# A change to a kernel

A Trainium2 kernel in raw Bass. Each change is traced through the code before it is run; then its result is given, and at the end why.

## The inputs

From the reference program:

~~~python
D_MODEL = 1024
BATCH = 1
SEQ = 512
DEPTH = 1
HEAD_DIM = 64
D_MIX = D_MODEL
GDN_HEADS = (D_MIX // 2) // HEAD_DIM
GDN_WIDTH = GDN_HEADS * HEAD_DIM
SWA_Q_HEADS = (D_MIX - GDN_WIDTH) // HEAD_DIM
SWA_KV_HEADS = 2
SWA_GROUP = SWA_Q_HEADS // SWA_KV_HEADS
SWA_WIDTH = SWA_Q_HEADS * HEAD_DIM
SWA_KV_WIDTH = SWA_KV_HEADS * HEAD_DIM
WINDOW = 128
CONV_WIDTH = 4
CHUNK = 64
D_FF = ((8 * D_MODEL // 3 + 255) // 256) * 256
PROJ_WIDTH = 4 * GDN_WIDTH + 2 * GDN_HEADS + SWA_WIDTH + 2 * SWA_KV_WIDTH
EPS = 1e-6
N_META = 16
N_BRANCH = 4
POOL_WINDOWS = (2, 4, 8, 16)
POOL_GROUP = 64
POOL_W = POOL_GROUP * 4
MLA_HEADS = 8
QK_NOPE = 64
QK_ROPE = 32
V_DIM = 64
Q_RANK = 256
KV_RANK = 128
ROPE_THETA = 10000.0
MLA_W = MLA_HEADS * V_DIM
Q_BLOCK = 128
CONF_W = 256
CONF_K = 31
SC_W = 256
SC_K = 3
IN_W = sum(IN_SPLITS)
_drawn_inputs = setup_inputs
def setup_inputs(seed=0):
    out = dict(first_inputs(seed))
    for name, value in second_inputs(seed + 1).items():
        if name != "x":
            out[name + "_2"] = value
    return out
def setup_inputs(seed=0):
    import zlib
    import numpy as np
    out = dict(_drawn_inputs(seed))
    spreads = {}
    factors = {'q_norm_w': 3.929,
     'k_norm_w': 4.373,
     'gate_bias_2': 8.0,
     'pool_scale_2': 19.297,
     'q_norm_g_2': 8.0,
     'kv_norm_g_2': 8.0,
     'conf_dw_b_2': 6.435,
     'conf_ln_g_2': 23.499,
     'conf_ln_b_2': 50.204,
     'sinks': 4.001}
    for name, (base, spread) in spreads.items():
        noise = np.random.default_rng([zlib.crc32(name.encode()), seed]).standard_normal(out[name].shape)
        drawn = base * np.exp(spread * noise) if base else spread * noise
        out[name] = __import__('jax').numpy.asarray(drawn.astype(out[name].dtype))
    for name, factor in factors.items():
        out[name] = (out[name] * factor).astype(out[name].dtype)
    return out
~~~

## The kernel

This version passes the check below. Parts that the changes do not touch are left out, as marked.

~~~python
from contextlib import ExitStack
import numpy as np
import concourse.bass as bass
from concourse import mybir
F32 = mybir.dt.float32
F32R = mybir.dt.float32r
ALU = mybir.AluOpType
ACT = mybir.ActivationFunctionType
AX = mybir.AxisListType
P = 128
D = 1024
KD = D // P
T = 512
META = 16
TM = T + META
HD = 64
GH = 8
NJ = GH // 2
CH = 64
# ... lines 20 to 38 left out
CONST_COLS = _at
CONST_FIRST = 3 * P
# ... lines 41 to 99 left out
def program(nc, a, out, known):
    ctx = ExitStack()
    counted, reached = {}, {}
    with ctx:
        sems = {}
        def sem(name):
            if name not in sems:
                sems[name] = ctx.enter_context(nc.semaphore(name))
            return sems[name]
        def signal(stage, *index):
            reached[stage] = reached.get(stage, 0) + 1
            counted[(stage,) + index] = reached[stage]
            return sem(stage), 1
        def done(stage, *index):
            return sem(stage), (known[(stage,) + index] if known else 1)
        def sb(name, width, rows=P):
            return ctx.enter_context(nc.sbuf_tensor(name, [rows, width], F32))
        banks = [ctx.enter_context(nc.psum_tensor(f"bank{i}", [P, 512], F32)) for i in range(8)]
        xT = sb("xT", KD * T)[:, :].rearrange("p (k t) -> p k t", k=KD)
        NS = 3
        PANEL = 2048
        ring = [sb(f"ring{i}", PANEL) for i in range(NS)]
        consts = sb("consts", CONST_COLS)
# ... lines 123 to 127 left out
        acc_buf = sb("acc", TM)
        tball = sb("tb", 2 * TM)
# ... lines 130 to 134 left out
        with ExitStack() as over:
            hscratch = over.enter_context(nc.sbuf_tensor("hscratch", [P, 2 * KD * TM], F32))
# ... lines 137 to 140 left out
        with ExitStack() as over:
            arena = over.enter_context(nc.sbuf_tensor("arena", [P, ARENA], F32))
# ... lines 143 to 148 left out
        ctx.enter_context(nc.sbuf_tensor("ybr_place", [P, 10 * T], F32))
# ... lines 150 to 152 left out
        def h_of(tag, s, k):
            return h_split[:, s, k, real] if tag == "3" else h_even[:, s, k, :]
# ... lines 155 to 157 left out
        ident, ones, onesbd = cst("ident"), cst("ones"), cst("onesbd")
# ... lines 159 to 162 left out
            def take(self, width, rows=P, lo=0):
                r = self.buf[lo:lo + rows, self.at:self.at + width]
                self.at += width
                assert self.at <= self.end, (self.at, self.end)
                return r
        small_cut = Cut(small)
        modT, modA1, modA2, cs = small_cut.take(48), small_cut.take(8), small_cut.take(8), small_cut.take(8)
        sinks, nega, dtb = small_cut.take(8), small_cut.take(1), small_cut.take(1)
        ssum, sroot, srstd = small_cut.take(4), small_cut.take(4), small_cut.take(4)
        hmeta = small_cut.take(8 * META)
# ... lines 173 to 180 left out
        msum = small_cut.take(2)
        epsc, eps64, eps96 = small_cut.take(1), small_cut.take(1), small_cut.take(1)
        cols = small_cut.take(128)
# ... lines 184 to 189 left out
        gates = A1.take(2 * T)
# ... lines 191 to 193 left out
        row_buf = [A1.take(T) for _ in range(2)]
        base1 = A1.at
# ... lines 196 to 205 left out
        pr = [B2.take(2 * (SINK + 1)).rearrange("p (h k) -> p h k", h=2) for _ in range(2)]
        prT = [B2.take(4 * WIN) for _ in range(2)]
        C1 = Cut(arena, 0)
# ... lines 209 to 219 stand in the diff
        factor_of = {"2": arena[:, 36 * T:37 * T]}
        def raw2(s, k):
            tile = 16 + k if s else k if k < 4 else 8 + k
            return a_buf[:, tile * T:(tile + 1) * T]
        def raw_of(tag, s, k):
            return raw2(s, k) if tag == "2" else raw3[:, s, k, real]
# ... lines 226 to 231 stand in the diff
        t1_all = G1.take(NJ * T).rearrange("p (j t) -> p j t", j=NJ)
        t2_all, ta_all = (G1.take(NJ * T).rearrange("p (j t) -> p j t", j=NJ) for _ in range(2))
        gE, gW, gA = ([by_chunk(t[:, j, :]) for j in range(NJ)] for t in (t1_all, t2_all, ta_all))
# ... lines 235 to 259 left out
        M2.at = rest2
# ... lines 261 to 263 left out
        at = base2 + 8 * T + 8 * TM + HD
# ... lines 265 to 295 left out
        fin = [O3.take(D) for _ in range(4)]
        fjunk = O3.take(512)
        panels, index_of, splits = [], {}, []
        def w_cols(w, c0, n, k0=0, kn=None):
            kn = kn or w.shape[0] // P - k0
            return w[k0 * P:(k0 + kn) * P, c0:c0 + n].rearrange("(k p) n -> p k n", p=P)
# ... lines 302 to 306 left out
        w_in, w_ada, w_out = a["w_in"][0], a["w_ada"][0], a["w_out"][0]
        w_gate, w_up, w_down = a["w_gate"][0], a["w_up"][0], a["w_down"][0]
        w_in2 = a["w_in_2"][0]
        def ada_panel(i):
            for h in range(2):
# ... lines 312 to 319 stand in the diff
                ada_panel(2 + i)
        panel("abk", KD, 168, [(0, 32, w_cols(w_in, 2048, 32)), (32, 8, w_cols(w_in, 2056, 8)),
                               (40, 128, w_cols(w_in, 2576, 128))])
        cols_panel("sv", w_in, 2704, 128)
        ada_panel(8)
        for i in range(2):
            cols_panel(f"sq{i}", w_in, 2064 + 256 * i)
        ada_panel(9)
# ... lines 328 to 331 left out
        for part, (c0, n) in enumerate(FFN_PARTS):
# ... lines 333 to 364 left out
        for half in range(2):
# ... lines 366 to 379 left out
        def W(name):
            i = index_of[name]
            _, kn, width, _ = panels[i]
            return ring[i % NS][:, 0:kn * width].rearrange("p (k n) -> p k n", k=kn)
# ... lines 384 to 387 left out
        def loaded(name):
            return sem(f"loaded{index_of[name] % NS}"), loaded_at[name]
        place, uses, held, turn = {}, [0] * 8, set(), [0]
        def open_tile(pe, *key, hold=False):
            while turn[0] % 8 in held:
                turn[0] += 1
            b = turn[0] % 8
            turn[0] += 1
            place[key] = b, uses[b] + 1
            uses[b] += 1
            if hold:
                held.add(b)
            if uses[b] > 1:
                pe.wait_ge(sem(f"bank{b}_read"), uses[b] - 1)
            return banks[b]
        def let_go(*key):
            held.discard(place[key][0])
        def fill(*key):
            return sem(f"bank{place[key][0]}_filled"), 1
        def filled(*key):
            return sem(f"bank{place[key][0]}_filled"), place[key][1]
        def read(*key):
            return sem(f"bank{place[key][0]}_read"), 1
        def copied(*key):
            return sem(f"bank{place[key][0]}_read"), place[key][1]
        def bank(*key):
            return banks[place[key][0]]
        def arrived(name, n=1):
            return sem("ld_" + name), 16 * n
# ... lines 417 to 419 left out
        def early_gate(i):
# ... lines 421 to 424 left out
            at = passing.index((m, b))
# ... lines 426 to 435 left out
        def splitter(eng, whole, rest):
            at = [0]
            def step(half=None):
# ... lines 439 to 447 left out
                if whole:
                    if i >= 2 and half != 1:
                        eng.wait_ge(*used(splits[i - 2]))
                    eng.wait_ge(*loaded(name))
# ... lines 452 to 461 left out
        def _(pe):
            mm, tr = nc.tensor.matmul, nc.tensor.transpose
            def project(key, name, c0, m, rhs, n, release=False, between={}):
# ... lines 465 to 468 left out
                for k in range(kn):
# ... lines 470 to 474 left out
                    for work, *index in between.get(k, ()):
# ... lines 476 to 478 left out
            def norm_stats(tag):
                o = open_tile(pe, "sum" + tag)
                pe.wait_ge(*done("sqsum" + tag, KD - 2))
                for b in range(4):
                    mm(o[:, b:b + 1], sacc[:, b * P:(b + 1) * P], ones[:, 0:1], start=True, stop=False)
                    if b == 0:
                        pe.wait_ge(*done("xsq" + tag, KD - 1))
                    last = mm(o[:, b:b + 1], hsq[1][:, b * P:(b + 1) * P], ones[:, 0:1], start=False, stop=True)
                last.then_inc(*fill("sum" + tag))
            def norm_spread(tag, dg):
                o = open_tile(pe, "spread" + tag)
                pe.wait_ge(*done("diag" + tag))
# ... lines 491 to 541 stand in the diff
                pe.wait_ge(*done("w_lo", name))
                hi, lo = split_of(name)
                for at, k in enumerate(order):
                    pe.wait_ge(*chunk_ready(k))
                    for o, (key, c0, n, rhs) in zip(outs, parts):
                        for i, (w, s) in enumerate(((hi, 0), (hi, 1), (lo, 0))):
                            last = mm(o[:, 0:n], w[:, k, c0:c0 + P], rhs(s, k), start=at + i == 0,
                                      stop=at == len(order) - 1 and i == 2)
                        if at == len(order) - 1:
                            last.then_inc(*fill(*key))
                    for work, *index in between.get(k, ()):
                        work(*index)
                last_tile_of[name] = parts[-1][0]
            def h_ready(tag):
                return lambda k: done("h" + tag, k)
            pick = cst("pick").rearrange("p (w j c) -> p w j c", w=2, j=NJ)
            length_tile = [None]
            def head_lengths(m):
                if m == 0:
                    length_tile[0] = open_tile(pe, "hsum", hold=True)
                    pe.wait_ge(*arrived("const_rest"))
                pe.wait_ge(*done("hsq", m))
                last = mm(length_tile[0][0:40, :], pick[:, m // 4, m % 4, :], hsq[m % 2], start=m == 0, stop=m == 7)
                last.then_inc(*(fill("hsum") if m == 7 else signal("hsum_step", m)))
                if m == 7:
# ... lines 567 to 573 stand in the diff
                    head_lengths(m - 4)
                if m >= 5 and m % 2 == 1:
                    ada((m - 5) // 2 + 4)
            project(("ab",), "abk", 0, P, hx, T)
            project(("sk",), "abk", 40, P, hx, T, release=True)
            project(("sv",), "sv", 0, P, hx, T, release=True)
# ... lines 580 to 582 left out
            def gate_rows(j):
# ... lines 584 to 586 left out
                for s, (r0, src) in enumerate(((0, rows_r[0]), (0, rows_r[1]), (HD, rows_r[0]))):
# ... lines 588 to 590 left out
            def gate_cols():
                for turned, (r0, r1, src) in enumerate(((0, 40, glog), (32, 72, grow))):
                    o = open_tile(pe, "cols", turned)
                    if turned == 0:
                        pe.wait_ge(*done("dve_vectors", "grows"))
# ... lines 596 to 599 left out
                    last.then_inc(*fill("cols", turned))
# ... lines 601 to 711 left out
            first, second = ([by_chunk(dd[j][:, s, :]) for j in range(NJ)] for s in range(2))
# ... lines 713 to 770 left out
            def out_at(j, n):
                at = (n % 2) * NJ * CH + j * CH
# ... lines 773 to 863 left out
            for part, (c0, n) in enumerate(FFN_PARTS):
                for i in range(c0 // 2, (c0 + n) // 2):
                    for name, key in (("g", "fg"), ("u", "fu")):
                        if i == 0 and name == "g":
                            first_tiles("g0", lambda k: done("raw2", k), [(("fg", c), P * c, T, raw2) for c in range(2)],
                                        between={1: [(norm_stats, "2")], 3: [(norm_spread, "2", diag)], 5: [(gate_shift,)]})
# ... lines 870 to 884 left out
            hx = lambda s, k: h_split[:, s, k, real]
# ... lines 886 to 897 left out
            first_tiles("cug", lambda k: done("raw3", k), [(("cgate", m, half), P * m, TM // 2, raw_all[half])
                                                           for m in range(2) for half in range(2)],
                        between={1: [(norm_stats, "3")], 3: [(norm_spread, "3", diag3)]})
# ... lines 901 to 906 left out
                o = open_tile(pe, "py", m)
# ... lines 908 to 1001 left out
                    o = open_tile(pe, "mm", i)
# ... lines 1003 to 1088 left out
            for m in range(2, KD):
                for b in range(4):
                    project(("gl", m, b), f"gl{m}{b // 2}", P * (b % 2), P, hx, T, release=b % 2 == 1,
                            between=amid_gl if (m, b) == (2, 0) else {})
# ... lines 1093 to 1104 left out
            for half in range(2):
                fo = [open_tile(pe, "fo", b, half, hold=True) for b in range(4)]
                for kp in range(2):
# ... lines 1108 to 1112 left out
                    for b in range(4):
                        for k in range(4):
                            for i, (s, w) in enumerate(((0, hi), (0, lo), (1, hi))):
                                last = mm(fo[b][:, :], mix_split[:, s, 4 * kp + k, b * P:(b + 1) * P], w[:, k, :],
                                          start=kp + k + i == 0, stop=kp == 1 and k == 3 and i == 2)
                        last.then_inc(*(fill("fo", b, half) if kp else signal("fo_part", half, b)))
                    last_tile_of[f"wo{half}{kp}"] = ("fo", 3, half)
                    if half + kp == 0:
# ... lines 1121 to 1132 stand in the diff
                        if before == "g0":
                            sp.wait_ge(*done("gate_acc", KD - 1))
                    else:
# ... lines 1136 to 1143 stand in the diff
                    for wname, nk in (branch_w[b] for b in branches_of[name[:2]]):
                        sp.dma_start(dst[:, k0:k0 + nk, :], w_cols(a[wname][0], P * int(name[2:]), P))\
                            .then_inc(sem(f"loaded{i % NS}"), 16)
                        k0 += nk
                elif name == "uq":
                    for k, c, src in parts:
                        sp.dma_start(dst[:, k, :].rearrange("p (h c) -> p h c", c=P)[:, :, c], src)\
                            .then_inc(sem(f"loaded{i % NS}"), 16)
                elif name == "ukv":
                    for k, h, src in parts:
                        sp.dma_start(dst[:, k, :].rearrange("p (h c) -> p h c", c=HD)[:, h, :], src)\
                            .then_inc(sem(f"loaded{i % NS}"), 16)
                else:
                    for c0, n, src in parts:
                        sp.dma_start(dst[:, :, c0:c0 + n], src).then_inc(sem(f"loaded{i % NS}"), 16)
            for b in range(4):
                for half in range(2):
                    c = slice(512 * half, 512 * half + 512)
                    sp.wait_ge(*done("fin", b, half))
                    sp.dma_start(out[0].rearrange("(b p) f -> b p f", p=P)[b][:, c], fin[b][:, c]).then_inc(sem("stored"), 16)
            sp.wait_ge(sem("stored"), 16 * 8)
        @block.gpsimd
        def _(pool):
# ... lines 1167 to 1171 left out
            for name, src, n in vec:
                r = V1_ROWS[name]
                pool.dma_start(rows1[r:r + n, :], src.rearrange("(r p) -> r p", p=P)).then_inc(sem("ld_rows"), 16)
            for name, src in (("gdn_norm", a["gdn_norm_w"]), ("qn", a["q_norm_w"]), ("kn", a["k_norm_w"])):
                r = V1_ROWS[name]
                for h in range(2):
                    pool.dma_start(rows1[r:r + 1, h * HD:(h + 1) * HD], src).then_inc(sem("ld_rows"), 16)
            pool.dma_start(rows2[0:48, :], a["conv_w"][0, :, 0, :].rearrange("k (m p) -> (k m) p", p=P))\
                .then_inc(sem("ld_rows"), 16)
            pool.dma_start(rows2[48:110, :], a["conf_dw_w_2"][0].rearrange("k (m p) -> (k m) p", p=P))\
                .then_inc(sem("ld_rows"), 16)
            pool.dma_start(rows2[110:116, :], a["sc_dw_w_2"][0].rearrange("k (m p) -> (k m) p", p=P))\
                .then_inc(sem("ld_rows"), 16)
            pool.dma_start(nega[0:8, :], a["a_log"][0].rearrange("(h o) -> h o", o=1)).then_inc(sem("ld_gate"), 16)
            pool.dma_start(dtb[0:8, :], a["dt_bias"][0].rearrange("(h o) -> h o", o=1)).then_inc(sem("ld_gate"), 16)
            pool.dma_start(sinks, a["sinks"].broadcast_to([P, 8])).then_inc(sem("ld_gate"), 16)
            nc.gpsimd.memset(poolw[:, :], 0.0).then_inc(*signal("poolw0"))
            pool.wait_ge(*done("poolw0"))
# ... lines 1190 to 1195 stand in the diff
                u = point - 2
                if not 0 <= u < len(SWU):
                    return
# ... lines 1199 to 1223 left out
            pool.wait_ge(*filled("ada", 9))
# ... lines 1225 to 1238 left out
            def square_sum(tag):
                for m in range(1, KD - 1):
# ... lines 1241 to 1243 left out
                    nc.gpsimd.tensor_tensor(sacc, sacc, hsq[m % 2], ALU.add).then_inc(*signal("sqsum" + tag, m))
# ... lines 1245 to 1247 left out
            pool.dma_start(rope_all, a["rope"]).then_inc(sem("ld_rope"), 16)
            for u, (i, h) in enumerate(MLU):
# ... lines 1250 to 1255 left out
                nc.gpsimd.tensor_tensor(meta_probs[i % 2][:, h * META:(h + 1) * META], v[:, 0:META],
                                        factor.broadcast_to([P, META]), ALU.mult).then_inc(*signal("mprob", u, "meta"))
                nc.gpsimd.tensor_tensor(v[:, META:n], v[:, META:n], factor.broadcast_to([P, n - META]), ALU.mult)\
                    .then_inc(*signal("mprob", u))
            pool.wait_ge(*done("m", 0))
            pool.dma_start(post[:, :], a["post_norm_g_2"].broadcast_to([P, D])).then_inc(sem("ld_post"), 16)
# ... lines 1262 to 1303 stand in the diff
                    if k:
                        act.wait_ge(*done("mod" + tag, k - 1))
                        hi_part("h" + tag, (k - 1,), h_of(tag, 0, k - 1), hpre[:, k - 1, :])
            def factor_out(tag):
                act.wait_ge(*done("xn" + tag, KD - 1))
                A(factor_of[tag], bank("spread" + tag)[:, :], ACT.Copy).then_inc(*read("spread" + tag))
# ... lines 1310 to 1318 stand in the diff
                act.wait_ge(*filled("pj", m))
                if m >= 3:
                    act.wait_ge(*done("conv", m - 3, 3))
                A(raw[m % 3][:, 3:], bank("pj", m)[:, :], ACT.Copy).then_inc(*read("pj", m))
            def conv_out(m):
                act.wait_ge(*done("conv", m, 3))
                A(qkv[:, m, :], qkv[:, m, :], ACT.Silu).then_inc(*signal("silu", m))
            act.wait_ge(*done("rawpad"))
            def head_square(m):
                if m >= 2:
                    act.wait_ge(*done("hsum_step", m - 2))
                act.wait_ge(*done("silu", m))
                A(hsq[m % 2], qkv[:, m, :], ACT.Square).then_inc(*signal("hsq", m))
# ... lines 1332 to 1337 stand in the diff
                    conv_out(m - 2)
                if 3 <= m < 11:
                    head_square(m - 3)
            act.wait_ge(*arrived("const_rest"))
# ... lines 1342 to 1346 left out
            A(row_buf[0][0:40, :], bank("hsum")[0:40, :], ACT.Sqrt, bias=epsc[0:40, :]).then_inc(*read("hsum"))
# ... lines 1348 to 1350 left out
            A(hsq[0], sk, ACT.Square).then_inc(*signal("hsq", 8))
# ... lines 1352 to 1356 left out
            A(row_buf[1], bank("sksum")[:, :], ACT.Sqrt, bias=epsc, scale=1.0 / HD).then_inc(*read("sksum"))
            act.wait_ge(*copied("ab"))
            A(gate_tmp[0][32:40, :], gate_tmp[3][32:40, :], ACT.Exp, scale=-1.0).then_inc(*signal("act_vectors", "egb"))
            act.wait_ge(*arrived("gate", 3))
            A(nega[0:8, :], nega[0:8, :], ACT.Exp).then_inc(*signal("act_vectors", "ealog"))
            act.wait_ge(*done("dve_vectors", "nabs"))
            A(gate_tmp[2][0:8, :], gate_tmp[2][0:8, :], ACT.Exp).then_inc(*signal("act_vectors", "eabs"))
            act.wait_ge(*done("act_vectors", "eabs"))
            A(gate_tmp[2][0:8, :], gate_tmp[2][0:8, :], ACT.Ln, bias=1.0).then_inc(*signal("act_vectors", "lnabs"))
            for m in range(4):
# ... lines 1367 to 1371 left out
                A(hsq[(9 + m) % 2], sq[:, m, :], ACT.Square).then_inc(*signal("hsq", 9 + m))
# ... lines 1373 to 1375 left out
            def decays(j):
                rows0 = by_chunk(bank("rows", j, 0)[:, :])
                if j == 0:
                    act.wait_ge(*copied("cols", 1))
# ... lines 1380 to 1388 left out
            A(rq, bank("sqsum")[:, 0:32], ACT.Sqrt, bias=eps64).then_inc(*read("sqsum"))
            for turned in range(2):
                act.wait_ge(*filled("cols", turned))
                cps = bank("cols", turned)[:, :].rearrange("p (n s j h) -> p h s n j", n=NC, s=2, h=2)
                for h in range(2):
                    rows = slice(h * HD, (h + 1) * HD)
                    for s2 in range(2):
                        last = A(colv[rows, :, 2 * turned + s2, :], cps[rows, h, s2, :, 0:NJ], ACT.Copy)
                        last.then_inc(*(read("cols", turned) if h and s2 else signal("part")))
# ... lines 1398 to 1407 left out
            def sw_exp(u):
# ... lines 1409 to 1414 left out
                for p in range(2):
                    A(pr[u % 2][:, p, SINK - wk:], sc[:, 2 * hp + p, SINK - wk:], ACT.Exp,
                      bias=snmax[:, s2 + p:s2 + p + 1], accum_out=ssumx[:, s2 + p:s2 + p + 1])\
# ... lines 1418 to 1483 left out
            for b in range(NB):
                act.wait_ge(*filled("go", b))
                part = bank("go", b)[:, :].rearrange("p (n j c) -> p j n c", n=2, j=NJ)
# ... lines 1487 to 1623 left out
            for m in range(2):
                act.wait_ge(*done("cnorm", m))
                A(conf_sum[:, m, :], conf_sum[:, m, :], ACT.Silu, scale=V1[:, V1_ROWS["ln_g"] + m:V1_ROWS["ln_g"] + m + 1],
                  bias=V1[:, V1_ROWS["ln_b"] + m:V1_ROWS["ln_b"] + m + 1]).then_inc(*signal("csilu", m))
# ... lines 1628 to 1682 left out
            for u in range(len(MLU) + 2):
# ... lines 1684 to 1690 left out
                if x >= 4 and x % 4 == 0 and x <= 32:
                    m, b = MIX_EARLY[x // 4 - 1]
                    dst, before = early_gate(x // 4 - 1)
                    if before:
                        act.wait_ge(*(done("gadd", *before) if before[1] else copied("y", *before)))
# ... lines 1696 to 1710 left out
            for m in range(2, KD):
# ... lines 1712 to 1722 left out
                if m == 2:
                    split_hi()
                    for m1 in range(2):
                        act.wait_ge(*done("macc", m1))
                        A(mix_split[:, 0, m1, :], mix_sum_of(m1), ACT.Copy, scale=0.5).then_inc(*signal("m_hi", m1))
# ... lines 1728 to 1745 left out
            for b in range(4):
                final_square(b, 1)
                act.wait_ge(*done("ftot", b))
                A(frs[:, b:b + 1], fss[:, 2 * b:2 * b + 1], ACT.Sqrt, scale=1.0 / D, bias=epsc).then_inc(*signal("froot", b))
        @block.vector
        def _(dve):
            v = nc.vector
            chain = [0]
            def link(ins):
                chain[0] += 1
                ins.then_inc(sem("dve_chain"), 1)
                dve.wait_ge(sem("dve_chain"), chain[0])
            def col(name, i=0, n=1):
# ... lines 1759 to 1765 stand in the diff
            split_lo = splitter(dve, None, lambda lo, src, hi: tt(lo, src, hi, ALU.subtract))
            def lo_part(stage, index, dst, src, hi):
                dve.wait_ge(*done(stage + "_hi", *index))
                tt(dst, src, hi.bitcast(F32), ALU.subtract).then_inc(*signal(stage, *index))
            def spread(tag, dg):
                dve.wait_ge(*(done("act_vectors", "root1") if tag == "1" else copied("sum" + tag)))
                link(v.reciprocal(srstd, sroot))
                for b in range(4):
# ... lines 1774 to 1785 stand in the diff
                            link(ts(acc, w[:, 0, :], c, None, ALU.mult))
                            continue
# ... lines 1788 to 1795 stand in the diff
                tt(modT[:, 4 * i:4 * i + 4], bank("ada", i)[:, 0:4], col("b_ada", 4 * i, 4), ALU.add)\
                    .then_inc(*read("ada", i))
            def normed(tag, stage):
                dve.wait_ge(*filled("spread" + tag))
                for k in range(KD):
                    ins = tt(hpre[:, k, :], xT[:, k, :], bank("spread" + tag)[:, :], ALU.mult)
                    ins.then_inc(*signal(stage, k))
                dve.wait_ge(*done(stage, KD - 1))
                v.engine_nop().then_inc(*read("spread" + tag))
            def h_rest(tag, chunks=range(KD)):
                for k in chunks:
                    lo_part("h" + tag, (k,), h_of(tag, 1, k), pre_of(tag, k), h_of(tag, 0, k))
            AHEAD = 3
            def normed_and_rest(tag, first_out, weight=None):
                dve.wait_ge(*filled("spread" + tag))
                src = bank("spread" + tag)[:, :]
                for k in range(KD + AHEAD):
                    if k < KD:
                        ins = (stt(out=pre_of(tag, k), in0=xT[:, k, :], scalar=col(weight, k), in1=src,
                                   op0=ALU.mult, op1=ALU.mult) if weight else
                               tt(pre_of(tag, k), xT[:, k, :], src, ALU.mult))
                        ins.then_inc(*signal("xn" + tag, k))
                    if k >= AHEAD:
                        h_rest(tag, [k - AHEAD])
                first_out()
            def raw_rest(tag, k, weight):
                hi = raw_of(tag, 0, k)
# ... lines 1823 to 1860 stand in the diff
            v.memset(raw[2][:, 0:3], 0.0).then_inc(*signal("rawpad"))
            def conv4(m):
                dve.wait_ge(*copied("pj", m))
                tap = lambda k: V2[:, 12 * k + m:12 * k + m + 1]
                ts(qkv[:, m, :], raw[m % 3][:, 0:T], tap(0), None, ALU.mult).then_inc(*signal("conv", m, 0))
                for k in range(1, 4):
                    dve.wait_ge(*done("conv", m, k - 1))
                    stt(out=qkv[:, m, :], in0=raw[m % 3][:, k:k + T], scalar=tap(k), in1=qkv[:, m, :],
# ... lines 1869 to 1874 stand in the diff
                        ada_mod(4 + (m - 5) // 2)
                    if m <= 7:
                        ada_sum(4 + (m - 1) // 2)
            ada_sum(8)
            dve.wait_ge(*copied("ab"))
            dve.wait_ge(*arrived("gate", 3))
# ... lines 1881 to 1886 stand in the diff
            link(ts(grow[0:8, :], grow[0:8, :], float(HD) ** -0.5, None, ALU.mult))
            split_lo()
            split_lo()
            ada_sum(9)
            dve.wait_ge(*copied("sksum"))
            link(v.reciprocal(row_buf[1], row_buf[1]))
            link(tt(wqk, col("qn"), col("kn"), ALU.mult))
            dve.wait_ge(*copied("sk"))
            stt(out=sk, in0=sk, scalar=wqk, in1=row_buf[1], op0=ALU.mult, op1=ALU.mult).then_inc(*signal("dve_vectors", "skn"))
            dve.wait_ge(*done("dve_vectors", "skn"))
            v.memset(rows_r[1].bitcast(F32), 0.0).then_inc(*signal("rows_r0", 1))
            def row_parts(i, src, hi_at, lo_at, r0):
                dve.wait_ge(*done("rows_r0", i))
                hi, lo = rows_r[i][hi_at:hi_at + 8, :], rows_r[i][lo_at:lo_at + 8, :]
                link(v.tensor_copy(hi, src[r0:r0 + 8, :]))
                return tt(lo, src[r0:r0 + 8, :], hi.bitcast(F32), ALU.subtract)
            link(row_parts(0, grow, HD, HD + 32, 0))
            dve.wait_ge(*done("act_vectors", "egb"))
# ... lines 1905 to 1910 left out
            dve.wait_ge(*done("act_vectors", "lnabs"))
            dve.wait_ge(*done("act_vectors", "ealog"))
# ... lines 1913 to 1915 left out
            v.tensor_tensor_scan(glog[0:8, :], cst("reset", 8), gate_tmp[1][0:8, :], 0.0, ALU.mult, ALU.add)\
                .then_inc(*signal("dve_vectors", "grows"))
            dve.wait_ge(*done("dve_vectors", "grows"))
# ... lines 1919 to 1922 left out
            dve.wait_ge(*copied("ada", 9))
            stt(out=modA2, in0=modT[:, 32:40], scalar=1.0, in1=col("norm2", 0, 8), op0=ALU.add, op1=ALU.mult)\
                .then_inc(*signal("dve_vectors", "modA2"))
# ... lines 1926 to 1946 left out
            def window(u):
                if u == 0:
                    dve.wait_ge(*arrived("alibi"))
# ... lines 1950 to 2040 left out
            for j in range(NJ):
# ... lines 2042 to 2044 left out
                for half in range(2):
                    dve.wait_ge(*filled("mq", j, half))
                    part = bank("mq", j, half)[:, :].rearrange("p (n t c) -> p n t c", n=4, t=2)
# ... lines 2048 to 2226 left out
            for m in range(2):
                dve.wait_ge(*copied("xv", m, 1))
                acc = cgx[m][:, 0:T]
# ... lines 2230 to 2341 left out
            for m in range(2, KD):
# ... lines 2343 to 2346 left out
                if m == 2:
                    for m1 in range(2):
                        part = mla_gate_buf[m1]
# ... lines 2350 to 2405 left out
def kernel(**inputs):
    import concourse.bacc as _bacc
    from concourse.bass_utils import run_bass_kernel_spmd as _run
    consts, alibi, rope = shape_constants()
# ... lines 2410 to 2419 left out
~~~

## The check

Each version is built for the chip and then run in the instruction-level simulator with its race detector on. The run must end, and the outputs must be finite and agree with the reference within bounds. A version can fail by a data race, a semaphore race, a deadlock, NaN or inf, wrong values, a read of memory that it has not written, or a refusal by the build. The simulator fills memory that was never written with NaN and refuses most reads of bytes that still belong to an earlier tile.

## Change 1, to the kernel above

~~~diff
--- before.py
+++ after.py
@@ -209,11 +209,19 @@
         x_in = C1.take(4 * D).rearrange("p (b f) -> p b f", b=4)
         rows1, rows2 = C1.take(P), C1.take(P)
         meta_in = C1.take(D)
+        c_rows = cols[0:KD, :]
+        early_ada = {(i, h): hscratch[:, (2 * n + h) * PANEL:(2 * n + h + 1) * PANEL] for n, i in enumerate((2, 0)) for h in range(2)}
+        early_ada |= {half: C1.take(PANEL) for half in ((3, 0), (3, 1), (1, 0))}
         C1b = Cut(arena, base1)
         hpre = C1b.take(KD * T).rearrange("p (k t) -> p k t", k=KD)
         rbc = C1b.take(META)
         diag = C1b.take(4 * P).rearrange("p (b t) -> p b t", b=4)
         gate_acc = C1b.take(2 * P)
+        early_ada[1, 1] = C1b.take(PANEL)
+        def ada_half(i, h):
+            return early_ada[i, h].rearrange("p (k n) -> p k n", k=4) if i < 4 else W(f"ada{i}{h}")
+        def ada_loaded(i, h):
+            return arrived(f"ada{i}{h}") if i < 4 else loaded(f"ada{i}{h}")
         diag3 = arena[:, 10 * T:11 * T].rearrange("p (b t) -> p b t", b=4)
         hpre3 = arena[:, 0:KD * T].rearrange("p (k t) -> p k t", k=KD)
         raw3 = arena_r[:, 22 * T:22 * T + 2 * KD * TM].rearrange("p (s k t) -> p s k t", s=2, k=KD)
@@ -226,6 +234,8 @@
         def pre_of(tag, k):
             return (hpre3 if tag == "3" else hpre)[:, k, :]
         adaacc = [post[:, 0:512], post[:, 512:1024]]
+        def acc_of(i):
+            return adaacc[{2: 0, 0: 1, 3: 0}.get(i, i % 2)]
         G1, G2 = Cut(arena, base1), Cut(hscratch)
         by_chunk = lambda t: t.rearrange("p (n c) -> p n c", n=NC)
         pairs_of = lambda t: t.rearrange("p t (n c) -> p n t c", n=NC)
@@ -312,8 +322,6 @@
                 panel(f"ada{i}{h}", 4, 512, [(0, 512, w_cols(w_ada, 512 * i, 512, 4 * h, 4))], split=False)
         def cols_panel(name, w, c0, n=256):
             panel(name, KD, n, [(0, n, w_cols(w, c0, n))])
-        for i in range(4):
-            ada_panel(i)
         for i in range(6):
             cols_panel(f"qkv{i}", w_in, 256 * i)
             if i in (2, 3, 4, 5):
@@ -491,51 +499,44 @@
                 for b in range(4):
                     last = mm(o[:, b * P:(b + 1) * P], ones, dg[:, b, :], start=True, stop=True)
                 last.then_inc(*fill("spread" + tag))
-            def ada_rows(i):
-                o = open_tile(pe, "adar", i)
-                pe.wait_ge(*done("act_vectors", "cs"))
-                for h in range(2):
-                    pe.wait_ge(*loaded(f"ada{i}{h}"))
-                    for k in range(4):
-                        last = mm(o[0:1, :], cs[:, 4 * h + k:4 * h + k + 1], W(f"ada{i}{h}")[:, k, :],
-                                  start=h + k == 0, stop=h == 1 and k == 3)
-                    last.then_inc(*(fill("adar", i) if h else signal("adarow_half", i)))
-            def ada_turn(i):
-                o = open_tile(pe, "ada", i)
-                pe.wait_ge(*copied("adar", i))
-                for c in range(4):
-                    last = mm(o[:, c:c + 1], row_buf[i % 2][0:1, c * P:(c + 1) * P], ones[0:1, 0:1], start=True, stop=True)
-                last.then_inc(*fill("ada", i))
             def ada(i):
                 o = open_tile(pe, "ada", i)
+                if i < 4:
+                    pe.wait_ge(*ada_loaded(i, 1))
+                    for k in range(4):
+                        for c in range(4):
+                            mm(o[:, c:c + 1], ada_half(i, 1)[:, k, c * P:(c + 1) * P], cs[:, 4 + k:5 + k],
+                               start=c + k == 0, stop=False)
                 pe.wait_ge(*done("adaacc", i))
                 for c in range(4):
-                    last = mm(o[:, c:c + 1], adaacc[i % 2][:, c * P:(c + 1) * P], ones[:, 0:1], start=True, stop=True)
+                    last = mm(o[:, c:c + 1], acc_of(i)[:, c * P:(c + 1) * P], ones[:, 0:1], start=i >= 4, stop=i >= 4 or c == 3)
                 last.then_inc(*fill("ada", i))
             pe.wait_ge(*arrived("const"))
-            pe.wait_ge(*arrived("x", 2))
+            pe.wait_ge(*arrived("c"))
+            tr(open_tile(pe, "c")[:, 0:KD], c_rows, ident[0:KD, 0:KD]).then_inc(*fill("c"))
+            pe.wait_ge(*arrived("x"))
             for k in range(KD):
                 o = open_tile(pe, "x", k)
                 for b in range(4):
                     last = tr(o[:, b * P:(b + 1) * P], x_in[:, b, k * P:(k + 1) * P], ident)
                 last.then_inc(*fill("x", k))
-            o = open_tile(pe, "meta")
-            for k in range(KD):
-                last = tr(o[:, k * META:(k + 1) * META], meta_in[0:META, k * P:(k + 1) * P], ident[0:META, 0:META])
-            last.then_inc(*fill("meta"))
-            ada(0)
+            pe.wait_ge(*copied("c"))
+            ada(2)
+            norm_spread("1", diag)
             pe.wait_ge(*arrived("rows", 20))
             o = open_tile(pe, "vec")
             tr(o[:, 0:V1_N], rows1[0:V1_N, :], ident[0:V1_N, 0:V1_N])
             tr(o[:, P:P + V2_N], rows2[0:V2_N, :], ident[0:V2_N, 0:V2_N]).then_inc(*fill("vec"))
-            ada(1)
-            norm_spread("1", diag)
-            o = open_tile(pe, "spreadmeta")
-            pe.wait_ge(*done("dve_vectors", "diagmeta"))
-            mm(o[:, 0:META], ones[0:META, :], rbc[0:META, 0:META], start=True, stop=True).then_inc(*fill("spreadmeta"))
-            ada_rows(3)
-            ada(2)
-            ada_turn(3)
+            ada(0)
+            def meta_columns():
+                pe.wait_ge(*arrived("meta"))
+                o = open_tile(pe, "meta")
+                for k in range(KD):
+                    last = tr(o[:, k * META:(k + 1) * META], meta_in[0:META, k * P:(k + 1) * P], ident[0:META, 0:META])
+                last.then_inc(*fill("meta"))
+                o = open_tile(pe, "spreadmeta")
+                pe.wait_ge(*done("dve_vectors", "diagmeta"))
+                mm(o[:, 0:META], ones[0:META, :], rbc[0:META, 0:META], start=True, stop=True).then_inc(*fill("spreadmeta"))
             hx = lambda s, k: h_even[:, s, k, :]
             def first_tiles(name, chunk_ready, parts, order=range(KD), between={}):
                 outs = [open_tile(pe, *part[0]) for part in parts]
@@ -567,7 +568,9 @@
                     let_go("hsum")
             for m in range(12):
                 if m == 0:
-                    first_tiles("qkv0", h_ready("1"), [(("pj", c), P * c, T, hx) for c in range(2)])
+                    first_tiles("qkv0", h_ready("1"), [(("pj", c), P * c, T, hx) for c in range(2)],
+                                between={1: [(ada, 3)], 3: [(ada, 1)]})
+                    meta_columns()
                 elif m > 1:
                     project(("pj", m), f"qkv{m // 2}", P * (m % 2), P, hx, T, release=m % 2 == 1)
                 if m >= 4:
@@ -1121,12 +1124,21 @@
                         turn_x()
         @block.sync
         def _(sp):
+            def load_ada(i):
+                for h in range(2):
+                    sp.dma_start(ada_half(i, h), w_cols(w_ada, 512 * i, 512, 4 * h, 4)).then_inc(sem(f"ld_ada{i}{h}"), 16)
+            sp.dma_start(x_in, a["x"][0].rearrange("(b p) f -> p b f", p=P)).then_inc(sem("ld_x"), 16)
+            load_ada(2)
+            load_ada(0)
             for i, (name, kn, width, parts) in enumerate(panels):
+                if name == "qkv1":
+                    load_ada(3)
+                    load_ada(1)
+                if name == "ada40":
+                    sp.dma_start(consts[:, CONST_FIRST:], a["consts"][:, CONST_FIRST:]).then_inc(sem("ld_const_rest"), 16)
                 if i >= NS:
                     before = panels[i - NS][0]
-                    if before[:4] == "ada3":
-                        sp.wait_ge(*(filled("adar", 3) if before[-1] == "1" else done("adarow_half", 3)))
-                    elif before.startswith("ada"):
+                    if before.startswith("ada"):
                         sp.wait_ge(*done("adaacc" if before[-1] == "1" else "adapart", int(before[3:-1])))
                     elif before in splits:
                         sp.wait_ge(*done("w_lo", before))
@@ -1136,8 +1148,6 @@
                         sp.wait_ge(*filled(*last_tile_of[before]))
                 if name == "out2":
                     sp.wait_ge(*filled("sol", NJ - 1, 1))
-                if name == "qkv1":
-                    sp.dma_start(consts[:, CONST_FIRST:], a["consts"][:, CONST_FIRST:]).then_inc(sem("ld_const_rest"), 16)
                 dst = W(name)
                 if parts is None:
                     k0 = 0
@@ -1190,6 +1200,8 @@
             for g in range(4):
                 r, c = (g % 2) * HD, (g // 2) * P + (g % 2) * HD
                 pool.dma_start(poolw[r:r + HD, c:c + HD], a["pool_w_2"][0, g]).then_inc(sem("ld_poolw"), 16)
+            pool.wait_ge(*done("adaacc", 1))
+            nc.gpsimd.memset(gates, 0.0).then_inc(*signal("gates0"))
             pool.wait_ge(*filled("gz", 3))
             pool.dma_start(alibi, a["alibi"]).then_inc(sem("ld_alibi"), 16)
             def window(point):
@@ -1262,42 +1274,41 @@
         @block.scalar
         def _(act):
             A = nc.scalar.activation
-            with nc.allow_non_contiguous_dma(reason="c, one float at a time"):
-                act.dma_start(cs, a["c"][0].rearrange("(k p) -> p k", p=P)).then_inc(sem("ld_c"), 16)
+            act.dma_start(c_rows, a["c"][0].rearrange("(k p) -> k p", p=P)).then_inc(sem("ld_c"), 16)
             act.dma_start(consts[:, 0:CONST_FIRST], a["consts"][:, 0:CONST_FIRST]).then_inc(sem("ld_const"), 16)
-            act.dma_start(x_in, a["x"][0].rearrange("(b p) f -> p b f", p=P)).then_inc(sem("ld_x"), 16)
-            act.dma_start(meta_in[0:META, :], a["meta_tokens_2"]).then_inc(sem("ld_x"), 16)
-            act.wait_ge(*arrived("c"))
-            A(cs, cs, ACT.Silu).then_inc(*signal("act_vectors", "cs"))
-            act.wait_ge(*arrived("x", 2))
+            act.dma_start(meta_in[0:META, :], a["meta_tokens_2"]).then_inc(sem("ld_meta"), 16)
+            act.wait_ge(*filled("c"))
+            A(cs, bank("c")[:, 0:KD], ACT.Silu).then_inc(*read("c"))
+            act.wait_ge(*arrived("x"))
             for b in range(4):
                 A(hpre[:, 0:2, :], x_in[:, b, :].rearrange("p (k t) -> p k t", k=2), ACT.Square,
                   accum_out=ssum[:, b:b + 1]).then_inc(*signal("xss", b))
                 act.wait_ge(*done("xss", b))
-            A(hpre[0:META, 0:2, :], meta_in[0:META, :].rearrange("p (k t) -> p k t", k=2), ACT.Square,
-              accum_out=msum[0:META, 0:1]).then_inc(*signal("act_vectors", "mss"))
             act.wait_ge(*done("dve_vectors", "eps"))
-            act.wait_ge(*done("act_vectors", "mss"))
             A(sroot, ssum, ACT.Sqrt, bias=epsc, scale=1.0 / D).then_inc(*signal("act_vectors", "root1"))
-            A(msum[0:META, 0:1], msum[0:META, 0:1], ACT.Sqrt, bias=epsc[0:META, :], scale=1.0 / D)\
-                .then_inc(*signal("act_vectors", "rootmeta"))
-            for k in range(KD):
+            for k in range(KD // 2, KD):
                 act.wait_ge(*filled("x", k))
                 A(xT[:, k, :], bank("x", k)[:, :], ACT.Copy).then_inc(*read("x", k))
-            act.wait_ge(*filled("meta"))
-            A(hmeta, bank("meta")[:, 0:8 * META], ACT.Copy).then_inc(*read("meta"))
             def root(tag, out, key, scale, bias):
                 act.wait_ge(*filled(*key))
                 A(out, bank(*key)[0:out.shape[0], 0:out.shape[1]], ACT.Sqrt, bias=bias, scale=scale).then_inc(*read(*key))
             act.wait_ge(*filled("vec"))
             A(V1[:, :], bank("vec")[:, 0:V1_N], ACT.Copy).then_inc(*signal("act_vectors", "v1"))
             A(V2[:, :], bank("vec")[:, P:P + V2_N], ACT.Copy).then_inc(*read("vec"))
+            act.wait_ge(*arrived("meta"))
+            A(tball[0:META, 0:D], meta_in[0:META, :], ACT.Square, accum_out=msum[0:META, 0:1]).then_inc(*signal("act_vectors", "mss"))
+            act.wait_ge(*done("act_vectors", "mss"))
+            A(msum[0:META, 0:1], msum[0:META, 0:1], ACT.Sqrt, bias=epsc[0:META, :], scale=1.0 / D)\
+                .then_inc(*signal("act_vectors", "rootmeta"))
             split_hi = splitter(act, lambda hi, src: A(hi, src, ACT.Copy), None)
             def hi_part(stage, index, dst, src):
                 A(dst, src, ACT.Copy).then_inc(*signal(stage + "_hi", *index))
             def modulate(tag, scale, shift):
                 for k in range(KD + 1):
                     if k < KD:
+                        if tag == "1" and k % 4 == 0:
+                            act.wait_ge(*done("modA1", k // 4))
+                            act.wait_ge(*copied("ada", k // 4))
                         act.wait_ge(*done("xn" + tag, k))
                         A(hpre[:, k, :], hpre[:, k, :], ACT.Identity, scale=scale[:, k:k + 1],
                           bias=modT[:, shift + k:shift + k + 1]).then_inc(*signal("mod" + tag, k))
@@ -1310,9 +1321,6 @@
             def raw_hi(tag, k, weight):
                 A(raw_of(tag, 0, k), xT[:, k, :], ACT.Copy, scale=weight).then_inc(*signal("raw" + tag + "_hi", k))
             split_hi()
-            act.wait_ge(*filled("adar", 3))
-            A(row_buf[1][0:1, :], bank("adar", 3)[0:1, :], ACT.Copy).then_inc(*read("adar", 3))
-            act.wait_ge(*done("dve_vectors", "modA1"))
             modulate("1", modA1, 0)
             split_hi()
             def conv_in(m):
@@ -1332,6 +1340,9 @@
             for m in range(14):
                 if m < 12:
                     conv_in(m)
+                    if m == 1:
+                        act.wait_ge(*filled("meta"))
+                        A(hmeta, bank("meta")[:, 0:8 * META], ACT.Copy).then_inc(*read("meta"))
                     if m % 2:
                         split_hi()
                 if m >= 2:
@@ -1759,7 +1770,6 @@
                 r = V1_ROWS[name] + i
                 return V1[:, r:r + n]
             tt, ts, stt = v.tensor_tensor, v.tensor_scalar, v.scalar_tensor_tensor
-            link(v.memset(gates, 0.0))
             v.memset(epsc, EPS)
             v.memset(eps64, EPS * HD)
             v.memset(eps96, EPS * QD).then_inc(*signal("dve_vectors", "eps"))
@@ -1774,12 +1784,15 @@
                     last = ts(dg[:, b, :], ident, srstd[:, b:b + 1], None, ALU.mult)
                     last.then_inc(*(signal("diag" + tag) if b == 3 else signal("part")))
             def ada_sum(i):
-                if i >= 2:
-                    dve.wait_ge(*filled("ada", i - 2 if i != 5 else 1))
-                acc = adaacc[i % 2]
-                for h in range(2):
-                    dve.wait_ge(*loaded(f"ada{i}{h}"))
-                    w = W(f"ada{i}{h}")
+                if i in (3, 1):
+                    dve.wait_ge(*filled("ada", 2 if i == 3 else 0))
+                elif i >= 4:
+                    dve.wait_ge(*filled("ada", {4: 3, 5: 1}.get(i, i - 2)))
+                acc = acc_of(i)
+                halves = 1 if i < 4 else 2
+                for h in range(halves):
+                    dve.wait_ge(*ada_loaded(i, h))
+                    w = ada_half(i, h)
                     for k in range(4):
                         c = cs[:, 4 * h + k:4 * h + k + 1]
                         if h + k == 0:
@@ -1788,8 +1801,8 @@
                         last = stt(out=acc, in0=w[:, k, :], scalar=c, in1=acc, op0=ALU.mult, op1=ALU.add)
                         if k < 3:
                             link(last)
-                    last.then_inc(*signal("adaacc" if h else "adapart", i))
-                    if h == 0:
+                    last.then_inc(*signal("adaacc" if h == halves - 1 else "adapart", i))
+                    if h < halves - 1:
                         dve.wait_ge(*done("adapart", i))
             def ada_mod(i):
                 dve.wait_ge(*filled("ada", i))
@@ -1823,38 +1836,46 @@
                 dve.wait_ge(*done("raw" + tag + "_hi", k))
                 stt(out=raw_of(tag, 1, k), in0=xT[:, k, :], scalar=weight, in1=hi.bitcast(F32), op0=ALU.mult, op1=ALU.subtract)\
                     .then_inc(*signal("raw" + tag, k))
-            dve.wait_ge(*done("act_vectors", "cs"))
+            for k in range(KD // 2):
+                dve.wait_ge(*filled("x", k))
+                v.tensor_copy(xT[:, k, :], bank("x", k)[:, :]).then_inc(*read("x", k))
+            dve.wait_ge(*copied("c"))
+            ada_sum(2)
+            spread("1", diag)
             ada_sum(0)
+            def scale_half(half):
+                ada_mod(2 + half)
+                dve.wait_ge(*copied("ada", 2 + half))
+                c = slice(4 * half, 4 * half + 4)
+                stt(out=modA1[:, c], in0=modT[:, 8 + 4 * half:12 + 4 * half], scalar=1.0, in1=col("norm1", 4 * half, 4),
+                    op0=ALU.add, op1=ALU.mult).then_inc(*signal("modA1", half))
+            for k in range(KD):
+                dve.wait_ge(*copied("x", k))
+            normed("1", "xn1")
+            dve.wait_ge(*done("act_vectors", "v1"))
+            scale_half(0)
+            ada_mod(0)
+            split_lo()
+            h_rest("1", range(2))
+            ada_sum(3)
+            h_rest("1", range(2, 4))
             ada_sum(1)
-            dve.wait_ge(*arrived("const"))
-            spread("1", diag)
+            scale_half(1)
+            ada_mod(1)
+            h_rest("1", range(4, 8))
             dve.wait_ge(*done("act_vectors", "rootmeta"))
             link(v.reciprocal(msum[0:META, 1:2], msum[0:META, 0:1]))
             ts(rbc[0:META, 0:META], ident[0:META, 0:META], msum[0:META, 1:2], None, ALU.mult)\
                 .then_inc(*signal("dve_vectors", "diagmeta"))
-            ada_sum(2)
-            for k in range(KD):
-                dve.wait_ge(*copied("x", k))
-            normed("1", "xn1")
-            dve.wait_ge(*done("act_vectors", "v1"))
-            ada_mod(0)
-            ada_mod(1)
-            split_lo()
-            ada_mod(2)
-            ada_mod(3)
-            dve.wait_ge(*copied("ada", 3))
-            stt(out=modA1, in0=modT[:, 8:16], scalar=1.0, in1=col("norm1", 0, 8), op0=ALU.add, op1=ALU.mult)\
-                .then_inc(*signal("dve_vectors", "modA1"))
-            h_rest("1")
-            split_lo()
-            dve.wait_ge(*copied("meta"))
+            split_lo()
             hm = hmeta.rearrange("p (k t) -> p k t", k=KD)
-            dve.wait_ge(*filled("spreadmeta"))
-            dve.wait_ge(*done("act_vectors", "v1"))
-            for k in range(KD):
-                last = stt(out=hm[:, k, :], in0=hm[:, k, :], scalar=col("pre", k), in1=bank("spreadmeta")[:, 0:META],
-                           op0=ALU.mult, op1=ALU.mult)
-                last.then_inc(*(read("spreadmeta") if k == KD - 1 else signal("part")))
+            def meta_scaled():
+                dve.wait_ge(*copied("meta"))
+                dve.wait_ge(*filled("spreadmeta"))
+                for k in range(KD):
+                    last = stt(out=hm[:, k, :], in0=hm[:, k, :], scalar=col("pre", k), in1=bank("spreadmeta")[:, 0:META],
+                               op0=ALU.mult, op1=ALU.mult)
+                    last.then_inc(*(read("spreadmeta") if k == KD - 1 else signal("part")))
             dve.wait_ge(*done("h1", KD - 1))
             for i in range(2):
                 v.memset(raw[i][:, 0:3], 0.0)
@@ -1869,6 +1890,8 @@
                         op0=ALU.mult, op1=ALU.add).then_inc(*signal("conv", m, k))
             for m in range(12):
                 conv4(m)
+                if m == 1:
+                    meta_scaled()
                 if m % 2:
                     split_lo()
                     if m >= 5:
@@ -1881,6 +1904,7 @@
             link(ts(gate_tmp[1][0:8, :], gate_tmp[3][0:8, :], dtb[0:8, :], None, ALU.add))
             stt(out=gate_tmp[2][0:8, :], in0=gate_tmp[1][0:8, :], scalar=-1.0, in1=gate_tmp[1][0:8, :], op0=ALU.mult, op1=ALU.min)\
                 .then_inc(*signal("dve_vectors", "nabs"))
+            dve.wait_ge(*done("gates0"))
             dve.wait_ge(*copied("hsum"))
             link(v.reciprocal(grow[0:40, :], row_buf[0][0:40, :]))
             v.memset(rows_r[0].bitcast(F32), 0.0).then_inc(*signal("rows_r0", 0))
~~~

### Trace

1. Hunks in diff order.
 - Buffers: `c_rows` is `cols[0:8, :]`. Panels for ada 2 and ada 0 go in `hscratch`; (3,0), (3,1), (1,0) go in `C1`; (1,1) goes in `C1b`. Adds `ada_half` and `ada_loaded`.
 - `acc_of` maps 2→0, 0→1, 3→0, 1→1.
 - `ada0` to `ada3` leave the ring panels.
 - PE: `ada_rows`/`ada_turn` are removed. `ada(i<4)` multiplies half 1 directly. New tile "c"; order is c, x, ada 2, spread1, vec, ada 0. Ada 3 and ada 1 run inside `first_tiles`, then `meta_columns`.
 - SP: x load, ada loads, `const_rest` moved to `ada40`.
 - Pool: `gates` memset after `adaacc` 1.
 - ACT: c through PSUM, x tiles 4..7 only, meta square into `tball`, new waits in `modulate`, `hmeta` copy at m == 1.
 - DVE: `gates` memset and const wait removed, x tiles 0..3 copied, sums reordered, `scale_half`, `h_rest` in pieces, `meta_scaled`.

2. Do the `hscratch` panels fit, and are they read before h overwrites them? Four panels of 2048 are 8192 columns, and the width is 2*8*528 = 8448. The h hi and lo writes start only after ACT passes `done("modA1", 0)` and `copied("ada", 0)`. The first follows the PE's ada 2 tile and the second its ada 0 tile, and both come after the DVE sums. This closes. `C1` grows to 4096+256+1024+3*2048 = 11520 columns; the lines that give `base1` are left out, so its distance from `C1b` cannot be formed.

3. Banks: c takes 0; x0..x6 take 1..7; x7 takes 0; ada 2 takes 1; spread1 takes 2; vec takes 3; ada 0 takes 4; pj0 and pj1 take 5 and 6; ada 3 takes 7; ada 1 takes 0; meta takes 1; spreadmeta takes 2. Tile x7 waits `bank0_read` >= 1, which is the Silu read of c. Ada 2 waits for the DVE's x0 copy, and meta waits for `ada_mod(2)`. None of these waits points back at the PE's own later work.

4. Does `ada(2)` accumulate properly with `start=c + k == 0` only? The Trainium skill, in "PSUM — Partial Sum Buffer", says that `first_mm` clears the bank's bits over the written quadrants, and that a later matmul overwrites where the bit is clear and adds where it is set. Column 0 at k=0 clears; columns 1..3 at k=0 overwrite; k=1..3 and the `acc_of` product add. Half 1 uses `cs[:, 4 + k:5 + k]` and the DVE half uses `cs[:, 0:4]`, so all eight chunks enter once. The missing `stop` on columns 0..2 has no effect on the hardware by the same page.

5. Accumulator reuse: sum 3 waits filled ada 2, sum 1 waits ada 0, sum 4 waits ada 3, sum 5 waits ada 1. Buffers are 0, 1, 0, 1, each read before its rewrite. `adaacc` is incremented by the DVE alone in the order 2, 0, 3, 1, 4.

6. Is `ident` safe for the DVE without its const wait? The DVE waits `filled("x", k)`, and the PE issued those transposes after `arrived("const")`. Ordered through the PE.

7. Start-up order. The DVE copies x0..x3, waits `copied("c")`, runs sum 2, then `spread("1")`, which needs `root1`. ACT issues `root1` before its x4..x7 copies. The PE's spread then passes on `diag`, and vec and ada 0 follow. DVE `normed` gives all eight `xn1`. `scale_half(0)` signals `modA1` = 1 and `ada_mod(0)` reads ada 0. The first `split_lo` meets ACT's first `split_hi`. No cycle so far.

8. ACT `modulate("1", modA1, 0)`, by trip:
 - k=0: waits `done("modA1", 0)` and `copied("ada", 0)`, mod 0 issued.
 - k=1: mod 1, then `hi_part` of chunk 0.
 - k=2: mod 2, then hi of chunk 1.
 - k=3: mod 3, then hi of chunk 2, so `h1_hi` = 3.
 - k=4: `if tag == "1" and k % 4 == 0` holds, so ACT waits `done("modA1", 1)`, that is `modA1` >= 2. Only after this, in the `if k:` part, comes `hi_part("h" + tag, (k - 1,), ...)` for chunk 3.

9. DVE over the same span: `h_rest("1", range(2))` needs `h1_hi` >= 2 and passes. `ada_sum(3)` needs filled ada 2 and the SP load sent before `qkv1`; panel index 1 is below NS=3, so SP holds no wait there. Then `h_rest("1", range(2, 4))`: chunk 2 needs `h1_hi` >= 3 and passes. Chunk 3 executes `dve.wait_ge(*done(stage + "_hi", *index))`, needing `h1_hi` >= 4.

10. Can anything else raise `modA1` to 2? The only signal is in `scale_half`, and `scale_half(1)` stands after `h_rest("1", range(2, 4))` and `ada_sum(1)` in the DVE's stream. Can anything else raise `h1_hi` to 4? The only signal is `hi_part` on ACT, which stands behind the k=4 wait. ACT waits for the DVE and the DVE waits for ACT. Each wait sits ahead of the needed instruction in its own stream, so timing cannot release it.

11. The PE passes ada 3 at its k=1 hook, then finishes chunk 2 and stops at `chunk_ready(3)`, which needs `h1` >= 4. It never reaches its k=3 hook with `ada(1)`. That also withholds `copied("ada", 1)`. Pool stops at `done("adaacc", 1)`.

12. Remaining places: the meta square fits `tball` (1024 of 1056 columns). DVE `split_lo` is still called twice before the conv loop. `grow` is written after `gates0`. The second panel set is read by the PE before pj0 and pj1 fill. None of these ranks ahead.

13. Weighing: the cycle between ACT at k=4 and the DVE at chunk 3 is certain on every schedule, and it comes before any output. The unseen `base1` leaves only a possible overlap. The forecast is a deadlock in the first modulation, with ACT held on `modA1` >= 2 and the DVE on `h1_hi` >= 4.

Verdict before the run: it deadlocks (chance of passing: 2 in 100).

### Result

The version deadlocked.

~~~text
DeadlockException: Deadlock detected!
simulate(): machine quiescent with 19 timeline(s) still parked — deadlock:
  Core 0: DVE waits for ACT, ACT waits for DVE.
  Core 0: DVE is stuck at I-10148 (TensorTensor, kernel.py:1779): h1_hi (Sem205) is 3 and must be >= 4. ACT I-8496 (Activation, kernel.py:1305) would add 1, but comes 2 instructions after I-8493, where ACT is stuck; 4 more instructions would add to it.
  Core 0: ACT is stuck at I-8493 (EventSemaphore, just before kernel.py:1313): modA1 (Sem202) is 1 and must be >= 2. DVE I-10161 (TensorScalarPtr, kernel.py:1850) would add 1, but comes 7 instructions 
~~~

## Trying a fix

Steps 8 to 11 found it: ACT waits for `modA1` >= 2 ahead of the `h1_hi` increment to 4 that the DVE needs. Since `ada(1)` also follows chunk 3 on the PE, the repair must issue chunk 3's `hi_part` before the second half's waits.

~~~diff
--- before.py
+++ after.py
@@ -1305,15 +1305,17 @@
                 A(dst, src, ACT.Copy).then_inc(*signal(stage + "_hi", *index))
             def modulate(tag, scale, shift):
-                for k in range(KD + 1):
-                    if k < KD:
-                        if tag == "1" and k % 4 == 0:
-                            act.wait_ge(*done("modA1", k // 4))
-                            act.wait_ge(*copied("ada", k // 4))
-                        act.wait_ge(*done("xn" + tag, k))
-                        A(hpre[:, k, :], hpre[:, k, :], ACT.Identity, scale=scale[:, k:k + 1],
-                          bias=modT[:, shift + k:shift + k + 1]).then_inc(*signal("mod" + tag, k))
-                    if k:
-                        act.wait_ge(*done("mod" + tag, k - 1))
-                        hi_part("h" + tag, (k - 1,), h_of(tag, 0, k - 1), hpre[:, k - 1, :])
+                group = KD // 2 if tag == "1" else KD
+                for k0 in range(0, KD, group):
+                    if tag == "1":
+                        act.wait_ge(*done("modA1", k0 // group))
+                        act.wait_ge(*copied("ada", k0 // group))
+                    for k in range(k0, k0 + group + 1):
+                        if k < k0 + group:
+                            act.wait_ge(*done("xn" + tag, k))
+                            A(hpre[:, k, :], hpre[:, k, :], ACT.Identity, scale=scale[:, k:k + 1],
+                              bias=modT[:, shift + k:shift + k + 1]).then_inc(*signal("mod" + tag, k))
+                        if k > k0:
+                            act.wait_ge(*done("mod" + tag, k - 1))
+                            hi_part("h" + tag, (k - 1,), h_of(tag, 0, k - 1), hpre[:, k - 1, :])
             def factor_out(tag):
                 act.wait_ge(*done("xn" + tag, KD - 1))
~~~

ACT now raises `h1_hi` to 4 before it waits for the second half. The DVE finishes chunk 3 and sum 1, the PE reaches `ada(1)`, and `scale_half(1)` and `ada_mod(1)` release ACT. Each stage keeps its signal order and totals. The patch adds no buffer. The remaining risk is a fault hidden so far: an overlap of the new panels with `C1b` or `gates`, whose offsets rest on left-out lines. A pass is the likelier outcome. Chance of passing: 77 in 100.

The patched version passed the check.

The run confirms that the cycle is gone; the patched version was not run on a chip. It cures the fault and keeps both halves' waits. It gives up one overlap: the scaling of chunk 4 is now issued after `hi_part` of chunk 3. "The repair must issue" is too strong: ending the DVE's piece at chunk 2 and moving `ada(1)` to the PE's k=2 hook would also break the cycle.

## Why change 1 failed

The rule comes from the code: a wait holds everything behind it in its engine's stream. Before the change, one wait on `modA1` stood ahead of `modulate`, and the DVE gave that signal before any `h_rest`, with every early ada tile ahead of `first_tiles` on the PE. A chip would hang too (not run); the Trainium skill, in "Debugging Trainium Hangs", lists unsatisfiable semaphore waits as a cause.

The trace in hindsight. The forecast was right, and by the real cause. Steps 8 to 10 decided it, and they hold. Step 2 left the distance between `C1` and `C1b` open because the lines giving `base1` are left out. Step 12's "`grow` is written after `gates0`" leans on left-out lines for where `grow` lies. The deadlock message names neither; the patched version keeps both arrangements and passed the check. Step 11's account of PE and Pool follows from the code; the printed part of the message names only DVE and ACT. The trace named no second fault, and the run of the patched version showed none.

To carry over. When a wait is added to an engine's stream, check whether any signal that now lies behind it is needed, directly or through another engine, before the wait can be satisfied. In a loop that issues chunk k and finishes chunk k-1, the finish of the previous chunk is such a signal.
